# A change to a kernel

A Trainium2 kernel in raw Bass. Each change is traced through the code before it is run; then its result is given, and at the end why.

## The inputs

From the reference program:

~~~python
D_MODEL = 1024
BATCH = 1
SEQ = 1024
DEPTH = 1
N_HEADS = 8
HEAD_DIM = 64
N_KV_HEADS = 2
GROUP = N_HEADS // N_KV_HEADS
ATTN_WIDTH = N_HEADS * HEAD_DIM
KV_WIDTH = 2 * N_KV_HEADS * HEAD_DIM
N_NSA_BRANCHES = 3
CMP_BLOCK = 32
CMP_STRIDE = 16
CMP_HIDDEN = 64
SEL_BLOCK = 64
SEL_TOP_N = 16
WINDOW = 512
Q_BLOCK = 128
POOL_GROUPS = 4
POOL_GROUP_DIM = 128
POOL_WIDTH = POOL_GROUPS * POOL_GROUP_DIM
POOL_WINDOWS = (2, 4, 8, 16)
N_MIXERS = 2
D_FF = 4 * D_MODEL
IN_WIDTH = ATTN_WIDTH + N_NSA_BRANCHES * KV_WIDTH + N_NSA_BRANCHES * N_HEADS + POOL_WIDTH + N_MIXERS * D_MODEL
EPS = 1e-6
NEG = -1e30
FORCE = 1e6
kernel_name = "nsa_pool_gated_hybrid"
_drawn_inputs = setup_inputs
def setup_inputs(seed: int = 0) -> dict:
    key = jax.random.key(seed)
    ks = jax.random.split(key, 16)
    def nrm(k, shape, fan_in):
        return jax.random.normal(k, shape, jnp.float32) * (fan_in ** -0.5)
    def gain(k, shape):
        return 1.0 + 0.02 * jax.random.normal(k, shape, jnp.float32)
    return {
        "x": jax.random.normal(ks[0], (BATCH, SEQ, D_MODEL), jnp.float32),
        "norm1_g": gain(ks[1], (DEPTH, D_MODEL)),
        "w_in": nrm(ks[2], (DEPTH, D_MODEL, IN_WIDTH), D_MODEL),
        "cmp_pe": 0.02 * jax.random.normal(ks[3], (DEPTH, 2, CMP_BLOCK, HEAD_DIM), jnp.float32),
        "cmp_w1": nrm(ks[4], (DEPTH, 2, CMP_BLOCK, HEAD_DIM, CMP_HIDDEN), CMP_BLOCK * HEAD_DIM),
        "cmp_w2": nrm(ks[5], (DEPTH, 2, CMP_HIDDEN, HEAD_DIM), CMP_HIDDEN),
        "w_attn_proj": nrm(ks[6], (DEPTH, ATTN_WIDTH, D_MODEL), ATTN_WIDTH),
        "w_pool": nrm(ks[7], (DEPTH, POOL_GROUPS, POOL_GROUP_DIM, POOL_GROUP_DIM), POOL_GROUP_DIM),
        "pool_scale": gain(ks[8], (DEPTH, POOL_WIDTH)),
        "w_pool_proj": nrm(ks[9], (DEPTH, POOL_WIDTH, D_MODEL), POOL_WIDTH),
        "w_out": nrm(ks[10], (DEPTH, D_MODEL, D_MODEL), D_MODEL),
        "norm2_g": gain(ks[11], (DEPTH, D_MODEL)),
        "w_ff1": nrm(ks[12], (DEPTH, D_MODEL, D_FF), D_MODEL),
        "w_ff2": nrm(ks[13], (DEPTH, D_FF, D_MODEL), D_FF),
        "final_g": gain(ks[14], (D_MODEL,)),
    }
def setup_inputs(seed=0):
    import zlib
    import numpy as np
    out = dict(_drawn_inputs(seed))
    spreads = {}
    factors = {'norm1_g': 4.742,
     'cmp_pe': 200.0,
     'pool_scale': 18.338,
     'norm2_g': 13.312,
     'final_g': 23.653}
    for name, (base, spread) in spreads.items():
        noise = np.random.default_rng([zlib.crc32(name.encode()), seed]).standard_normal(out[name].shape)
        drawn = base * np.exp(spread * noise) if base else spread * noise
        out[name] = __import__('jax').numpy.asarray(drawn.astype(out[name].dtype))
    for name, factor in factors.items():
        out[name] = (out[name] * factor).astype(out[name].dtype)
    return out
~~~

## The kernel

This version passes the check below. Parts that the changes do not touch are left out, as marked.

~~~python
import concourse.bass as bass
from concourse import mybir
from contextlib import ExitStack
def hybrid_trunk(nc, x, norm1_g, w_in, cmp_pe, cmp_w1, cmp_w2, w_attn_proj, w_pool, pool_scale,
                 w_pool_proj, w_out, norm2_g, w_ff1, w_ff2, final_g, out):
    f32 = mybir.dt.float32
    f32r = mybir.dt.float32r
    ALU = mybir.AluOpType
    ACT = mybir.ActivationFunctionType
    P = 128
    S, D = x.shape[1], x.shape[2]
    KT = D // P
    TT = S // P
    HALF = 512
    FF = w_ff1.shape[2]
    HEADS, HD, GROUPS = 8, 64, 2
    GR = HEADS // GROUPS
    WIN_TILES = 512 // P
    NCMP, CSTRIDE, CBLOCK = 63, 16, 32
    CP = 64
    NEG = -1e30
    EPS = 1e-6
    O_GATE = HEADS * HD + 3 * 2 * GROUPS * HD
    O_POOL = O_GATE + 3 * HEADS
    O_MERGE = O_POOL + 512
    NG = 3 * HEADS
    PAD = 16
    U_POOL, U_GATE, U_KC, U_VC, U_KS, U_VS, U_KW, U_VW, U_Q = 0, 4, 5, 6, 7, 8, 9, 10, 11
    N1 = 15
    NZ = N1
    N3 = NZ + 2 * KT
    N4 = N3 + KT
    N5 = N4 + KT
    ROUNDS = FF // D
# ... lines 35 to 41 stand in the diff
    w_pp_u = w_pool_proj[0].rearrange("(k p) n -> p k n", p=P)
    w_out_u = w_out[0].rearrange("(k p) n -> p k n", p=P)
    w_ff1_u = w_ff1[0].rearrange("(k p) n -> p k n", p=P)
    w_ff2_u = w_ff2[0].rearrange("(k p) n -> p k n", p=P)
    ctx = ExitStack()
    with ctx:
        def sem(name):
            return ctx.enter_context(nc.semaphore(name))
        START = (nc.sbuf_base + 63) // 64 * 64
        END = nc.sbuf_usable_end
        cursor = [START]
        def size_of(shape):
            n = 4
            for d in shape[1:]:
                n *= d
            return (n + 31) // 32 * 32
        def place(name, shape, dt=f32):
            off = cursor[0]
# ... lines 60 to 70 stand in the diff
        g2, psc = gcol[:, 0:KT], gcol[:, KT:]
        qscale = place("qscale", [P, N1])
# ... lines 73 to 89 stand in the diff
        TW = place("TW", [P, (WIN_TILES + 1) * P])
        TC = place("TC", [P, TT, CP])
        REGION = cursor[0]
        ORDER = [7, 1, 6, 2, 5, 3, 4, 0]
        ITER = [(g, i) for g in range(GROUPS) for i in ORDER]
# ... lines 95 to 99 left out
        def n_row(i):
            return n_slc(i) + n_win(i) + CP
# ... lines 102 to 106 left out
        vC = place("vC", [CP, GROUPS, 2 * HD], f32r)
        QUERIES = cursor[0]
        qraw = place("qraw", [P, 2, GR, P])
        qh = place("qh", [P, 2, GR, P], f32r)
        ql = place("ql", [P, 2, GR, P], f32r)
        STAGE = cursor[0]
        PB.append(place("prob1", [P, GR, n_row(3)]))
# ... lines 114 to 125 stand in the diff
        assert after_x == QUERIES and cursor[0] <= STAGE
        cursor[0] = STAGE
        g1b = place("g1b", [P, D])
        sqj = place("sqj", [P, D])
        grow = place("grow", [KT + 4, P])
        g1row = place("g1row", [1, D])
        cursor[0] = REGION
        up = place("up", [P, 4, PAD + S])
        tA = place("tA", [P, PAD + S])
        tB = place("tB", [P, PAD + S])
        icnt = place("icnt", [P, 4, PAD])
        wp = place("wp", [P, 4, P])
        gate_t = place("gate_t", [P, TT * NG])
        assert cursor[0] <= after_x
        cursor[0] = STAGE
        stage = place("stage", [P, 2, S])
        ldA = place("ldA", [P, GROUPS, S])
        ldB = place("ldB", [P, GROUPS, S])
        gtd = place("gtd", [NG, S])
        pe2 = place("pe2", [P, 2, CBLOCK // 2])
        cb = place("cb", [HD, 2])
# ... lines 147 to 152 stand in the diff
        ohi = place("ohi", [P, 4, S], f32r)
        olo = place("olo", [P, 4, S], f32r)
        ylo = place("ylo", [P, 4, S], f32r)
        RAW = cursor[0]
        xT = place("xT", [P, KT, S])
        TAIL = cursor[0]
# ... lines 159 to 162 left out
        cursor[0] = QUERIES - size_of([P, 2, S])
        oraw = [None, place("oraw1", [P, 2, S])]
        oraw[0] = place("oraw0", [P, 2, S])
        assert RAW <= QUERIES - size_of([P, 2, S]) and cursor[0] <= TAIL
        cursor[0] = ARENA
        h2hi = place("h2hi", [P, KT, S], f32r)
        h2lo = place("h2lo", [P, KT, S], f32r)
        assert cursor[0] == RAW
        cursor[0] = TAIL
# ... lines 172 to 174 left out
        r2 = place("r2", [P, S])
        sqt = place("sqt", [P, HALF])
        sqa = place("sqa", [P, S])
        cursor[0] = ARENA
        gfb = place("gfb", [P, D])
        sqo = place("sqo", [P, D])
        ost = place("ost", [P, 2, D])
        psU = ctx.enter_context(nc.psum_tensor("psU", [P, 4, HALF], f32))
        psX = ctx.enter_context(nc.psum_tensor("psX", [P, 4, HALF], f32))
        psS0 = psU[:, 0:2, :].rearrange("p b n -> p (b n)")
        psS1 = psU[:, 2:4, :].rearrange("p b n -> p (b n)")
        proj = nc.dram_tensor("proj_scratch", [N1 * P, S], f32).ap()
        oscr = nc.dram_tensor("attn_scratch", [HEADS * HD, S], f32).ap()
        zscr = nc.dram_tensor("gate_scratch", [2 * D, S], f32).ap()
        x_in = [sem(f"x_in{t}") for t in range(TT)]
# ... lines 190 to 195 left out
        chain_p, chain_v = sem("chain_p"), sem("chain_v")
        ss_ready, rms_ready, rstd_ready = sem("ss_ready"), sem("rms_ready"), sem("rstd_ready")
# ... lines 198 to 201 left out
        u_in, pool_w_in, pooled = sem("u_in"), sem("pool_w_in"), sem("pooled")
        gate_in, vs_in, vw_in, ks_in, kw_in = sem("gate_in"), sem("vs_in"), sem("vw_in"), sem("ks_in"), sem("kw_in")
        icnt_ready, pad_ready = sem("icnt_ready"), sem("pad_ready")
        st_z = [sem("st_z0"), sem("st_z1")]
# ... lines 206 to 212 stand in the diff
        s_slc, s_win, m_slc, m_win = sem("s_slc"), sem("s_win"), sem("m_slc"), sem("m_win")
        nb_ready, exp_done, p_ready = sem("nb_ready"), sem("exp_done"), sem("p_ready")
        t_done, pt_hi, pt_lo, pv_done = sem("t_done"), sem("pt_hi"), sem("pt_lo"), sem("pv_done")
        o_half, o_ready = sem("o_half"), sem("o_ready")
        st_o = [sem("st_o0"), sem("st_o1")]
        o_in, yo_hi, yo_lo, z_ready = [sem("o_in0"), sem("o_in1")], sem("yo_hi"), sem("yo_lo"), sem("z_ready")
# ... lines 219 to 227 left out
        gf_in, fin_t, fin_ss, fin_rms, fin_r, fin_o = (sem("gf_in"), sem("fin_t"), sem("fin_ss"),
                                                             sem("fin_rms"), sem("fin_r"), sem("fin_o"))
# ... lines 230 to 249 left out
        def branch_cols(i):
            a, b = n_slc(i), n_slc(i) + n_win(i)
            return (0, a), (a, b), (b, b + CP)
# ... lines 253 to 258 left out
        def fin_bank(t):
            return (psU if t >= 6 else psX)[:, 2 * (t % 2):2 * (t % 2) + 2].rearrange("p b n -> p (b n)")
        def turn_bank(t, q):
            return (psX[:, q], psX[:, 2 + q], psU[:, 2 + q])[t % 3]
        block = ctx.enter_context(nc.Block())
        @block.sync
        def _(sp):
            def load(n, src, slot):
                sp.wait_ge(w_hi, n - 1)
                sp.wait_ge(w_lo, n - 1)
                sp.dma_start(wraw[:, slot], src).then_inc(w_raw[slot], 16)
            sp.dma_start(g1row[:], norm1_g).then_inc(g1_in, 16)
            for t in range(TT // 2):
                sp.dma_start(xt[:, t, :], x[0, t * P:(t + 1) * P, :]).then_inc(x_in[t], 16)
            sp.dma_start(wraw[:, 0], w_in_u[:, :, bass.ds(proj_col(0), P)]).then_inc(w_raw[0], 16)
            for t in range(TT // 2, TT):
                sp.dma_start(xt[:, t, :], x[0, t * P:(t + 1) * P, :]).then_inc(x_in[t], 16)
            sp.dma_start(wraw[:, 1], w_in_u[:, :, bass.ds(proj_col(1), P)]).then_inc(w_raw[1], 16)
# ... lines 277 to 283 stand in the diff
            def load_unit(n):
                if n < N1:
                    load(n, w_in_u[:, :, bass.ds(proj_col(n), P)], n % 2)
                elif n < N3:
# ... lines 288 to 291 left out
            def load_parts(n, slot, low, high):
                sp.wait_ge(w_hi, n - 1)
                sp.wait_ge(w_lo, n - 1)
                sp.dma_start(wraw[:, slot, 0:4], low).then_inc(w_raw[slot], 16)
                sp.dma_start(wraw[:, slot, 4:8], high).then_inc(w_raw[slot], 16)
# ... lines 297 to 301 left out
            def load_shifted(dst, unit, s):
                src = rows(unit).rearrange("(g d) t -> d g t", d=HD)
                sp.dma_start(dst[0:HD], src).then_inc(s, 16)
                sp.dma_start(dst[HD:P, :, 0:S - 1], src[:, :, 1:S]).then_inc(s, 16)
            def load_twice(dst, unit, s):
                src = rows(unit).rearrange("(g d) t -> d g t", d=HD)
                for side in range(2):
                    sp.dma_start(dst[side * HD:(side + 1) * HD], src).then_inc(s, 16)
            def load_q(it):
# ... lines 311 to 313 left out
                src = proj[U_Q * P + g * GR * HD:U_Q * P + (g + 1) * GR * HD, i * P:(i + 1) * P]
                for side in range(2):
                    sp.dma_start(qraw[side * HD:(side + 1) * HD, it % 2], src.rearrange("(r d) t -> d r t", d=HD)) \
# ... lines 317 to 319 left out
            for n in range(N1):
# ... lines 321 to 329 left out
                if n == U_KC:
                    sp.dma_start(gtd[:], rows(U_GATE)[0:NG]).then_inc(gate_in, 16)
# ... lines 332 to 335 left out
                if n == 9:
                    sp.wait_ge(misc, M_KHID)
                    sp.dma_start(ldA[:, 0], rows(U_VS)).then_inc(vs_in, 16)
                if n == 10:
                    sp.wait_ge(misc, M_VHID)
# ... lines 341 to 344 left out
                if n == 12:
                    sp.wait_ge(misc, N_MISC)
# ... lines 347 to 349 left out
                    sp.wait_ge(misc_ev, N_MISC)
# ... lines 351 to 374 left out
            def load_o(g):
                for s in range(2):
                    sp.wait_ge(st_o[s], 16 * (NIT // GROUPS // 2) * (g + 1))
# ... lines 378 to 390 left out
            load_o(0)
            sp.wait_ge(pv_done, first_block[NIT])
            load_x(0, True, 0)
            load_x(1, True, 1)
# ... lines 395 to 400 stand in the diff
            load_x(2, False, 0)
            load_ab(N3 + 3, (N3 + 1) % 2, 3)
            load_gates(1, False)
            with sp.Fori(1, KT // 2 - 1) as j:
# ... lines 405 to 429 left out
            def store_out(t):
                sp.wait_ge(fin_o, t + 1)
                sp.dma_start(out[0, t * P:(t + 1) * P, :], ost[:, t % 2]).then_inc(st_out[t % 2], 16)
            for i in range(HALVES):
                m = i % KT
                load(NL + i, w_ff2_u[:, KT * (ROUNDS - 1):KT * ROUNDS, m * P:(m + 1) * P], (NL + i) % 2)
                if i == 3:
                    sp.wait_ge(u_done, 2 * NL)
                    sp.dma_start(gfb[:], final_g.partition_broadcast(P)).then_inc(gf_in, 16)
                if i >= HALVES - TT // 2:
                    store_out(i - (HALVES - TT // 2))
            for t in range(TT // 2, TT):
                store_out(t)
            for s in range(2):
                sp.wait_ge(st_out[s], 16 * TT // 2)
        @block.gpsimd
        def _(pool):
            count = [0]
            def link(ins):
                count[0] += 1
                ins.then_inc(chain_p, 1)
                pool.wait_ge(chain_p, count[0])
            link(pool.memset(ident[:], 0.0))
            link(pool.affine_select(out=ident[:], in_=ident[:], compare_op=ALU.not_equal, fill=1.0, base=0,
# ... lines 454 to 456 left out
            link(pool.memset(qscale[:], 1.0))
# ... lines 458 to 463 left out
            pool.iota(T1[:], pattern=[[1, S]], base=-(S - P), channel_multiplier=-1,
# ... lines 465 to 467 left out
            link(pool.iota(TC[:], pattern=[[-P, TT], [CSTRIDE, CP]], base=CBLOCK - 1, channel_multiplier=-1,
                           allow_small_or_imprecise_dtypes=True))
            pool.affine_select(out=T1[:], in_=T1[:], compare_op=ALU.is_ge, fill=NEG, base=S - P,
                               pattern=[[-1, S]], channel_multiplier=1)
            link(pool.affine_select(out=TW[:], in_=TW[:], compare_op=ALU.is_ge, fill=NEG, base=WIN_TILES * P,
                                    pattern=[[-1, (WIN_TILES + 1) * P]], channel_multiplier=1))
            link(pool.affine_select(out=TC[:], in_=TC[:], compare_op=ALU.is_ge, fill=NEG, base=-(CBLOCK - 1),
                                    pattern=[[P, TT], [-CSTRIDE, CP]], channel_multiplier=1))
            link(pool.affine_select(out=TW[:, 0:P], in_=TW[:, 0:P], compare_op=ALU.is_gt, fill=NEG, base=0,
                                    pattern=[[1, P]], channel_multiplier=-1))
            link(pool.memset(TC[:, :, NCMP:CP], NEG))
            link(pool.memset(cvalid[:], 1.0))
            link(pool.affine_select(out=cvalid[:], in_=cvalid[:], compare_op=ALU.is_ge, fill=0.0, base=-(CBLOCK - 1),
                                    pattern=[[0, 1]], channel_multiplier=1))
            pool.wait_ge(xt_ready, TT)
# ... lines 483 to 485 left out
            link(pool.iota(icnt[:], pattern=[[0, 4], [1, PAD]], base=1, channel_multiplier=0,
# ... lines 487 to 490 left out
            pool.memset(chid[:, :, :, NCMP:CP], 0.0).then_inc(consts, 1)
            for n in range(NZ + 2, N3):
# ... lines 493 to 495 left out
                nc.gpsimd.tensor_tensor(wlo[:, n % 2], wraw[:, n % 2], whi[:, n % 2].bitcast(f32), ALU.subtract).then_inc(w_lo, 1)
            for m in range(KT):
                for h in range(2):
# ... lines 499 to 503 left out
                    else:
                        link(pool.tensor_tensor(sqt[:], xs, xs, ALU.mult))
                        pool.wait_ge(sq_sum, s)
                        pool.tensor_tensor(sqa[:, h * HALF:(h + 1) * HALF], sqa[:, h * HALF:(h + 1) * HALF], sqt[:],
                                           ALU.add).then_inc(sq_sum, 1)
                        pool.wait_ge(sq_sum, s + 1)
        @block.scalar
        def _(act):
            def split_hi(n, slot, raw_count, first=False, used=None):
# ... lines 513 to 515 left out
                nc.scalar.activation(whi[:, slot], wraw[:, slot], ACT.Copy).then_inc(w_hi, 1)
            def square(t):
# ... lines 518 to 522 left out
                nc.scalar.activation(sqj[:], xt[:, t, :], ACT.Square, accum_out=ssum[:, t:t + 1]).then_inc(ss_ready, 1)
            def root(t):
                act.wait_ge(ss_ready, t + 1)
                nc.scalar.activation(msq[:, t:t + 1], ssum[:, t:t + 1], ACT.Sqrt, scale=1.0 / D, bias=epsb[:]).then_inc(rms_ready, 1)
            def h_high(t):
                act.wait_ge(xt_ready, t + 1)
                for q in range(2):
                    nc.scalar.activation(ahi[:, 4 * q:4 * q + 4, t * P:(t + 1) * P],
                                         turn_bank(t, q).rearrange("p (k t) -> p k t", k=4), ACT.Copy).then_inc(h_hi, 1)
# ... lines 532 to 534 left out
            nc.scalar.activation(g1b[:], psU[:, 0:2].rearrange("p b n -> p (b n)"), ACT.Copy).then_inc(g1_ready, 1)
# ... lines 536 to 555 left out
            for t in range(5, TT):
                h_high(t)
            def evac_proj(n, slot, col, reuse=None):
                act.wait_ge(u_done, 2 * n + 1)
                if reuse is not None:
                    act.wait_ge(st_proj[slot], reuse)
# ... lines 562 to 567 stand in the diff
            def value_hi(s, vt, q):
                act.wait_ge(misc, s)
                ps = psX[:, (s - 1) % 4].rearrange("p (t g d) -> p t g d", t=4, g=GROUPS)
                nc.scalar.activation(vt[:, 4 * q:4 * q + 4, :, 0:HD], ps, ACT.Copy).then_inc(v_hi, 1)
            def key_hi(dst, src, s):
                act.wait_ge(s, 32)
                nc.scalar.activation(dst[:], src[:], ACT.Copy).then_inc(k_hi, 1)
            def query_hi(it):
# ... lines 576 to 578 left out
                nc.scalar.activation(qh[:, it % 2], qraw[:, it % 2], ACT.Copy).then_inc(q_hi, 1)
            for n in range(N1):
                if n:
                    split_hi(n + 1, (n + 1) % 2, raw_need(n + 1), used=3 if n == 1 else None)
                if n == N1 - 1:
# ... lines 584 to 592 stand in the diff
                    value_hi(M_VS + 1, vS, 1)
                    key_hi(kS, ldB, ks_in)
                if n == 12:
                    act.wait_ge(misc, M_GATE)
                    nc.scalar.activation(gate_t[:], psX[:, (M_GATE - 1) % 4, 0:TT * NG], ACT.Tanh, scale=0.5).then_inc(gate_tanh, 1)
                    value_hi(M_VW, vW, 0)
                    value_hi(M_VW + 1, vW, 1)
# ... lines 600 to 609 left out
            def prob_hi(B, kind):
                rows = CP if kind == "cmp" else P
# ... lines 612 to 614 left out
                nc.scalar.activation(pth[0:rows, B % 2], psX[0:rows, B % 2], ACT.Copy).then_inc(pt_hi, 1)
            def out_half(it):
# ... lines 617 to 619 left out
                nc.scalar.activation(otmp[:], psX[HD:P, 2], ACT.Copy).then_inc(o_half, 1)
            def gate_hi(q, h):
# ... lines 622 to 624 left out
                nc.scalar.activation(zst[:, h], psX[:, 3], ACT.Tanh, scale=0.5).then_inc(z_ready, 1)
# ... lines 626 to 651 left out
            def part_hi(dst, src):
                nc.scalar.activation(dst, src, ACT.Copy).then_inc(yo_hi, 1)
            split_hi(N3, N3 % 2, raw_need(N3))
            for h in range(2):
                part_hi(yhi[:, :, h * HALF:(h + 1) * HALF], yraw[:, :, h * HALF:(h + 1) * HALF])
# ... lines 657 to 662 left out
            act.wait_ge(yo_lo, 5)
            def mixed(m, u):
                act.wait_ge(xr_t, m + 1)
                nc.scalar.activation(xT[:, 0:4, bass.ds(P * m, P)],
                                     psX[:, 2 * u].rearrange("p (k t) -> p k t", k=4), ACT.Copy).then_inc(xT_a, 1)
                for h in range(2):
                    act.wait_ge(c_sum, 2 * m + h + 1)
                    nc.scalar.activation(ahi[:, bass.ds(m, 1), h * HALF:(h + 1) * HALF], ct[:, h:h + 1], ACT.Copy,
# ... lines 671 to 676 left out
            def out_evac(m):
                for h in range(2):
                    act.wait_ge(res[h], m + 1)
                    nc.scalar.activation(h2hi[:, bass.ds(m, 1), h * HALF:(h + 1) * HALF], xT[:, bass.ds(m, 1), h * HALF:(h + 1) * HALF],
                                         ACT.Copy, scale=g2[:, bass.ds(m, 1)]).then_inc(h2_hi, 1)
# ... lines 682 to 686 left out
            def up_evac(n, u, s, t):
# ... lines 688 to 690 left out
                for h in range(2):
                    act.wait_ge(rsq_ready, s + h + 1)
                    nc.scalar.activation(ahi[:, bass.ds(t, 1), h * HALF:(h + 1) * HALF], rsq[:, h:h + 1], ACT.Copy).then_inc(hid_hi, 1)
# ... lines 694 to 707 left out
            def square_f(t):
# ... lines 709 to 711 left out
                nc.scalar.activation(sqo[:], fin_bank(t), ACT.Square, accum_out=ssum[:, t:t + 1]).then_inc(fin_ss, 1)
            def root_f(t):
                act.wait_ge(fin_ss, t + 1)
                nc.scalar.activation(msq[:, t:t + 1], ssum[:, t:t + 1], ACT.Sqrt, scale=1.0 / D, bias=epsb[:]).then_inc(fin_rms, 1)
            for i in range(HALVES):
                if i + 1 < HALVES:
# ... lines 718 to 720 left out
                    nc.scalar.activation(whi[:, n % 2], wraw[:, n % 2], ACT.Copy).then_inc(w_hi, 1)
                if FIN_STEP <= i < FIN_STEP + TT // 2:
                    square_f(i - FIN_STEP)
                    root_f(i - FIN_STEP)
            for t in range(TT // 2, TT):
                square_f(t)
                if t > TT // 2:
                    root_f(t - 1)
            root_f(TT - 1)
        @block.vector
        def _(dve):
            count = [0]
            def link(ins):
                count[0] += 1
                ins.then_inc(chain_v, 1)
                dve.wait_ge(chain_v, count[0])
            def split_lo(n, slot):
                dve.wait_ge(w_hi, n + 1)
# ... lines 739 to 747 stand in the diff
                    dve.wait_ge(h_hi, 2 * t + q + 1)
                    last = nc.vector.tensor_tensor(alo[:, 4 * q:4 * q + 4, t * P:(t + 1) * P],
                                                   turn_bank(t, q).rearrange("p (k t) -> p k t", k=4),
                                                   ahi[:, 4 * q:4 * q + 4, t * P:(t + 1) * P].bitcast(f32), ALU.subtract)
# ... lines 752 to 779 left out
            def wait_misc():
                step[0] += 1
                dve.wait_ge(misc, step[0])
                return psX[:, (step[0] - 1) % 4]
            def pool_mix(k):
                cur, bufs = up[:, k], [tA, tB]
                for d in range(k + 1):
                    nxt = bufs[d % 2]
                    link(nc.vector.tensor_tensor(nxt[:, PAD:], cur[:, PAD:], cur[:, PAD - 2 ** d:PAD + S - 2 ** d], ALU.add))
# ... lines 789 to 791 left out
                link(nc.vector.tensor_scalar(dst[:, 2 * PAD:], cur[:, 2 * PAD:], 2.0 ** -(k + 1), None, ALU.mult))
                nc.vector.tensor_tensor(up[:, k, PAD:], dst[:, PAD:], up[:, k, PAD:], ALU.subtract).then_inc(pooled, 1)
                dve.wait_ge(pooled, k + 1)
            def take_y(s):
                k, h = s // 2, s % 2
                ps = wait_misc()
                nc.vector.tensor_scalar(yraw[:, k, h * HALF:(h + 1) * HALF], ps, psc[:, k:k + 1], None,
                                        ALU.mult).then_inc(misc_ev, 1)
            def value_lo(vt, q, count):
                ps = wait_misc().rearrange("p (t g d) -> p t g d", t=4, g=GROUPS)
                dve.wait_ge(v_hi, count)
                nc.vector.tensor_tensor(vt[:, 4 * q:4 * q + 4, :, HD:], ps, vt[:, 4 * q:4 * q + 4, :, 0:HD].bitcast(f32),
                                        ALU.subtract).then_inc(misc_ev, 1)
            def key_lo(b, dst, src):
                dve.wait_ge(k_hi, b + 1)
                nc.vector.tensor_tensor(dst[HD:P], src[HD:P], dst[HD:P].bitcast(f32), ALU.subtract).then_inc(k_ready, 1)
# ... lines 808 to 814 stand in the diff
                dve.wait_ge(gelu_tanh, b + 1)
                nc.vector.scalar_tensor_tensor(out=chid[:, b, :, 0:NCMP], in0=cz[:, 0:n2].rearrange("p (g c) -> p g c", g=GROUPS),
                                               scalar=1.0, in1=cu[:, b, 0:n2].rearrange("p (g c) -> p g c", g=GROUPS),
                                               op0=ALU.add, op1=ALU.mult).then_inc(misc_ev, 1)
            def compressed(b):
                ps = wait_misc()[:, 0:P]
                if b == 0:
                    link(nc.vector.tensor_scalar(kcs[:], ps, 0.5, None, ALU.mult))
                    link(nc.vector.tensor_copy(kC[:].rearrange("p g c -> p (g c)"), kcs[:]))
                    nc.vector.tensor_tensor(kC[HD:P].rearrange("p g c -> p (g c)"), kcs[HD:P],
                                            kC[HD:P].rearrange("p g c -> p (g c)").bitcast(f32), ALU.subtract).then_inc(misc_ev, 1)
                else:
                    link(nc.vector.tensor_scalar(kcs[0:CP], ps[0:CP], 0.5, None, ALU.mult))
                    kv = kcs[0:CP].rearrange("c (g d) -> c g d", g=GROUPS)
                    link(nc.vector.tensor_copy(vC[:, :, 0:HD], kv))
                    nc.vector.tensor_tensor(vC[:, :, HD:], kv, vC[:, :, 0:HD].bitcast(f32), ALU.subtract).then_inc(misc_ev, 1)
# ... lines 831 to 833 left out
            for n in range(N1):
# ... lines 835 to 840 left out
                if n == 0:
                    dve.wait_ge(pad_ready, 1)
                    nc.vector.reciprocal(icnt[:], icnt[:]).then_inc(icnt_ready, 1)
# ... lines 844 to 847 left out
                    pool_mix(1)
                if n == 6:
                    ps = wait_misc()
                    nc.vector.tensor_copy(pe2[:].rearrange("p b j -> p (b j)"), ps[:, 0:CBLOCK]).then_inc(misc_ev, 1)
# ... lines 852 to 858 stand in the diff
                    hidden(0)
                if n == 9:
                    compressed(0)
                    hidden(1)
# ... lines 863 to 872 left out
                if n == 12:
                    wait_misc()
                    dve.wait_ge(gate_tanh, 1)
                    link(nc.vector.tensor_scalar(gates[:].rearrange("p t h b -> p (t h b)"), gate_t[:], 1.0, 0.5, ALU.add, ALU.mult))
                    nc.vector.tensor_scalar(gates[:, 0, :, 0:1], gates[:, 0, :, 0:1], cvalid[:, 0:1], None, ALU.mult).then_inc(misc_ev, 1)
# ... lines 878 to 881 left out
            def maxima(it, r):
# ... lines 883 to 893 left out
                nc.vector.tensor_tensor_reduce(out=row[:, r, 0:a], in0=psS0[:, 0:a], in1=T1[:, S - a:S], scale=1.0, scalar=-3e38,
                                               op0=ALU.add, op1=ALU.max, accum_out=mx[:, it % 2, r, 0:1]).then_inc(m_slc, 1)
                dve.wait_ge(s_win, e + 1)
                nc.vector.tensor_tensor_reduce(out=row[:, r, a:b], in0=psS1[:, 0:b - a], in1=TW[:, (WIN_TILES + 1) * P - (b - a):],
                                               scale=1.0, scalar=-3e38, op0=ALU.add, op1=ALU.max, accum_out=mx[:, it % 2, r, 1:2])
                nc.vector.tensor_tensor_reduce(out=row[:, r, b:b + CP], in0=psS1[:, b - a:b - a + CP], in1=TC[:, i], scale=1.0,
                                               scalar=-3e38, op0=ALU.add, op1=ALU.max, accum_out=mx[:, it % 2, r, 2:3]).then_inc(m_win, 1)
                dve.wait_ge(m_win, e + 1)
                nc.vector.tensor_scalar(nb[:, it % 2, r], mx[:, it % 2, r], -2.0 ** -(head + 1), None, ALU.mult).then_inc(nb_ready, 1)
            def weights(it, r):
# ... lines 904 to 908 left out
                link(nc.vector.reciprocal(w, esum[:, it % 2, r]))
                nc.vector.tensor_tensor(w[:, 0:2], gates[:, i, head, 1:3], w[:, 0:2], ALU.mult)
                link(nc.vector.tensor_tensor(w[:, 2:3], gates[:, i, head, 0:1], w[:, 2:3], ALU.mult))
# ... lines 912 to 914 left out
            def prob_lo(B, kind):
                rows = CP if kind == "cmp" else P
                dve.wait_ge(pt_hi, B + 1)
                nc.vector.tensor_tensor(ptl[0:rows, B % 2], psX[0:rows, B % 2], pth[0:rows, B % 2].bitcast(f32),
                                        ALU.subtract).then_inc(pt_lo, 1)
            def out_sum(it):
# ... lines 921 to 923 left out
                nc.vector.tensor_tensor(ostg[:, it % 2], psX[0:HD, 2], otmp[:], ALU.add).then_inc(o_ready, 1)
# ... lines 925 to 948 left out
            def part_lo(dst, src, hi, count):
                dve.wait_ge(yo_hi, count)
                nc.vector.tensor_tensor(dst, src, hi.bitcast(f32), ALU.subtract).then_inc(yo_lo, 1)
            dve.wait_ge(w_lo, N3)
            split_lo(N3, N3 % 2)
            for h in range(2):
                cols = slice(h * HALF, (h + 1) * HALF)
                part_lo(ylo[:, :, cols], yraw[:, :, cols], yhi[:, :, cols], h + 1)
# ... lines 957 to 962 left out
            def mix(n, m, u):
                dve.wait_ge(xr_t, m + 1)
                nc.vector.tensor_copy(xT[:, 4:8, bass.ds(P * m, P)],
                                      psX[:, 2 * u + 1].rearrange("p (k t) -> p k t", k=4)).then_inc(xT_v, 1)
                for h in range(2):
                    dve.wait_ge(u_done, 2 * n + h + 1)
                    dve.wait_ge(mg_in[h], 16 * (m + 1))
                    nc.vector.scalar_tensor_tensor(out=mt[:, 0], in0=mg[:, h, 0], scalar=1.0, in1=psU[:, 2 * h], op0=ALU.add,
                                                   op1=ALU.mult)
                    nc.vector.scalar_tensor_tensor(out=mt[:, 1], in0=mg[:, h, 1], scalar=1.0, in1=psU[:, 2 * h + 1], op0=ALU.add,
                                                   op1=ALU.mult).then_inc(ab_read, 1)
                    dve.wait_ge(ab_read, 2 * m + h + 1)
                    nc.vector.tensor_tensor(ct[:, h], mt[:, 0], mt[:, 1], ALU.add).then_inc(c_sum, 1)
                    dve.wait_ge(c_sum, 2 * m + h + 1)
                for h in range(2):
                    cols = slice(h * HALF, (h + 1) * HALF)
                    dve.wait_ge(c_hi, 2 * m + h + 1)
                    nc.vector.scalar_tensor_tensor(out=alo[:, bass.ds(m, 1), cols], in0=ct[:, h:h + 1], scalar=0.5,
                                                   in1=ahi[:, bass.ds(m, 1), cols].bitcast(f32), op0=ALU.mult,
# ... lines 982 to 988 left out
            dve.wait_ge(xT_a, TT)
            dve.wait_ge(xT_v, TT)
            def out_evac(n, u, m, s):
                for h in range(2):
                    dve.wait_ge(u_done, 2 * n + h + 1)
                    cols = slice(h * HALF, (h + 1) * HALF)
                    nc.vector.tensor_tensor(xT[:, bass.ds(m, 1), cols], psU[:, 2 * u + h:2 * u + h + 1],
                                            xT[:, bass.ds(m, 1), cols], ALU.add).then_inc(res[h], 1)
# ... lines 997 to 1007 left out
            def up_evac(s, c, t):
# ... lines 1009 to 1011 left out
                for h in range(2):
                    dve.wait_ge(hid_hi, s + h + 1)
                    nc.vector.tensor_tensor(alo[:, bass.ds(t, 1), h * HALF:(h + 1) * HALF], rsq[:, h:h + 1],
                                            ahi[:, bass.ds(t, 1), h * HALF:(h + 1) * HALF].bitcast(f32), ALU.subtract).then_inc(hid_lo, 1)
                dve.wait_ge(hid_lo, s + 2)
            def down_evac(n, u, m, s):
                for h in range(2):
# ... lines 1019 to 1022 left out
                    nc.vector.tensor_tensor(xT[:, bass.ds(m, 1), cols], xT[:, bass.ds(m, 1), cols], f2t[:, h:h + 1], ALU.add).then_inc(res[h], 1)
            def norm2_factor():
                for h in range(2):
                    cols = slice(h * HALF, (h + 1) * HALF)
                    dve.wait_ge(ms_done, h + 1)
                    link(nc.vector.tensor_scalar(r2[:, cols], psX[:, h], 1.0 / D, EPS, ALU.mult, ALU.add))
                    nc.vector.reciprocal(r2[:, cols], r2[:, cols]).then_inc(r2_ready, 1)
# ... lines 1030 to 1048 left out
                    down(j)
            mlp_round(0, first=True)
            with dve.Fori(1, ROUNDS - 1) as r:
                mlp_round(r)
# ... lines 1053 to 1063 stand in the diff
                cols = slice(h * HALF, (h + 1) * HALF)
                if i + 1 < HALVES:
                    split_lo(NL + i + 1, (NL + i + 1) % 2)
                dve.wait_ge(u_done, 2 * NL + i + 1)
                nc.vector.tensor_tensor(f2t[:, i % 2], psU[:, i % 4], r2[:, cols], ALU.mult).then_inc(mul_r2, 1)
                dve.wait_ge(mul_r2, 2 * KT * (ROUNDS - 1) + i + 1)
                nc.vector.tensor_tensor(xT[:, m, cols], xT[:, m, cols], f2t[:, i % 2], ALU.add).then_inc(res[h], 1)
                if i == FIN_STEP:
                    dve.wait_ge(gf_in, 16)
                if FIN_STEP <= i < FIN_STEP + TT // 2:
                    result(i - FIN_STEP)
            for t in range(TT // 2, TT):
                if t > TT // 2:
                    result(t - 1)
            result(TT - 1)
        @block.tensor
        def _(pe):
            def three(ps, slot, k, w, hi, lo, cols, start, stop):
                nc.tensor.matmul(ps, whi[:, slot, w], hi[:, k, cols], start=start, stop=False)
                nc.tensor.matmul(ps, whi[:, slot, w], lo[:, k, cols], start=False, stop=False)
                return nc.tensor.matmul(ps, wlo[:, slot, w], hi[:, k, cols], start=False, stop=stop)
# ... lines 1085 to 1100 left out
            def turn_x(t):
# ... lines 1102 to 1104 left out
                for k in range(KT):
                    last = nc.tensor.transpose(turn_bank(t, k // 4)[:, (k % 4) * P:(k % 4 + 1) * P], xt[:, t, k * P:(k + 1) * P], ident[:])
                last.then_inc(xt_ready, 1)
            for t in range(TT // 2):
                turn_x(t)
            pe.wait_ge(w_lo, 1)
            pe.wait_ge(h_lo, TT // 2)
            part(0, 0, 2, 0, ahi, alo, 0)
            turn_x(4)
            part(0, 2, 4, 0, ahi, alo, 0)
# ... lines 1115 to 1117 left out
            part(0, 4, KT, 0, ahi, alo, 0)
# ... lines 1119 to 1121 left out
            part(0, 0, 2, 1, ahi, alo, 2)
            turn_x(7)
            part(0, 2, KT, 1, ahi, alo, 2)
            def proj_before(n, peeled):
                def before(h, k):
                    if k == 0:
                        pe.wait_ge(h_lo, 4 * (h + 1))
                        if peeled >= 2:
                            pe.wait_ge(ev[h], n - 1)
# ... lines 1131 to 1143 stand in the diff
                last.then_inc(misc, 1)
            def encodings_hidden():
# ... lines 1146 to 1160 stand in the diff
                b = bank()
                if br == 0:
                    last = nc.tensor.matmul(b[:, 0:GROUPS * CP], cw2[:, 0], chid[:, 0].rearrange("p g c -> p (g c)"), start=True, stop=True)
                else:
                    for g in range(GROUPS):
                        last = nc.tensor.matmul(b[0:CP, g * HD:(g + 1) * HD], chid[:, 1, g], cw2[:, 1, 0:HD], start=True, stop=True)
                last.then_inc(misc, 1)
            def pool_product(k, h):
                if h == 0:
                    pe.wait_ge(pooled, k + 1)
                nc.tensor.matmul(bank(), wp[:, k], up[:, k, PAD + h * HALF:PAD + (h + 1) * HALF], start=True, stop=True).then_inc(misc, 1)
            def value_turn(src, s, q):
# ... lines 1173 to 1175 left out
                for t in range(4):
                    last = nc.tensor.transpose(b[:, t * P:(t + 1) * P], src[:, (4 * q + t) * P:(4 * q + t + 1) * P], ident[:])
                last.then_inc(misc, 1)
            def gate_turn():
                pe.wait_ge(gate_in, 16)
                b = bank()
                for t in range(TT):
                    last = nc.tensor.transpose(b[:, t * NG:(t + 1) * NG], gtd[:, t * P:(t + 1) * P], ident[0:NG, 0:NG])
                last.then_inc(misc, 1)
            for n in range(N1):
                if n < 2:
                    pe.wait_ge(gain_ready, 1)
                    part(1, 0, KT, n, ahi, alo, 2 * n, proj_before(n, n))
                else:
                    unit(n, n % 2, ahi, alo, 2 * (n % 2), proj_before(n, n))
# ... lines 1191 to 1199 left out
                if n == 10:
                    compressed(1)
                    assert step[0] == M_CMP
# ... lines 1203 to 1205 left out
                if n == 11:
                    for s in range(4, 8):
                        pool_product(s // 2, s % 2)
                    assert step[0] == M_POOL
# ... lines 1210 to 1215 left out
            assert step[0] == N_MISC, step[0]
            def scores(it, r):
# ... lines 1218 to 1237 left out
                nc.tensor.matmul(psS1[:, w:w + CP], qh[:, s, r], kC[:, g], start=True, stop=False)
                nc.tensor.matmul(psS1[:, w:w + CP], ql[:, s, r], kC[:, g], start=False, stop=True).then_inc(s_win, 1)
            def turn(it, B, kind, kb):
# ... lines 1241 to 1243 left out
                width = CP if kind == "cmp" else P
                col = prob_col(i, kind, kb)
                for r in range(GR):
                    last = nc.tensor.transpose(psX[0:width, B % 2, r * P:(r + 1) * P], PB[it % 2][:, r, col:col + width], ident[:])
                last.then_inc(t_done, 1)
            def values(it, B, kind, kb):
# ... lines 1250 to 1255 left out
                rows = CP if kind == "cmp" else P
                nc.tensor.matmul(psX[:, 2], v, pth[0:rows, B % 2], start=first, stop=False)
                nc.tensor.matmul(psX[:, 2], v, ptl[0:rows, B % 2], start=False, stop=final).then_inc(pv_done, 1)
            def gates(q, lo, hi):
                n, slot = NZ + q, (NZ + q) % 2
                for h, k in [divmod(c, KT) for c in range(lo, hi)]:
# ... lines 1262 to 1265 left out
                    last = three(psX[:, 3], slot, k, k, ahi, alo, slice(h * HALF, (h + 1) * HALF), k == 0, k == KT - 1)
                    if k == KT - 1:
                        last.then_inc(u_done, 1)
            pe.wait_ge(misc_ev, N_MISC)
# ... lines 1270 to 1299 left out
            def mixers(n, slot, m, t_slot, peeled):
# ... lines 1301 to 1308 left out
                for k in range(KT):
                    last = nc.tensor.transpose(psX[:, 2 * t_slot + k // 4, (k % 4) * P:(k % 4 + 1) * P], xr[:, t_slot, k * P:(k + 1) * P], ident[:])
# ... lines 1311 to 1315 left out
                def attention_part(h):
                    for k in range(4):
                        if peeled == 0 and k % 2 == 0:
                            pe.wait_ge(yo_lo, 3 if k == 0 else 4 + h)
                        last = three(psU[:, 2 * h], slot, k, k, ohi, olo, slice(h * HALF, (h + 1) * HALF), k == 0, k == 3)
                    last.then_inc(u_done, 1)
                if peeled == 0:
                    for h in range(2):
                        pe.wait_ge(yo_lo, h + 1)
# ... lines 1325 to 1346 left out
            for u in range(2):
                unit(N4 + u, (N4 + u) % 2, ahi, alo, 2 * u, out_before(u, True))
            with pe.Fori(1, KT // 2) as j:
                for u in range(2):
                    unit(N4 + u + 2 * j, (N4 + u) % 2, ahi, alo, 2 * u, out_before(2 * j + u, False))
# ... lines 1352 to 1369 left out
            def norm2_sums():
                pe.wait_ge(sq_sum, 2 * KT)
                for h in range(2):
                    nc.tensor.matmul(psX[:, h], ones[:], sqa[:, h * HALF:(h + 1) * HALF], start=True, stop=True).then_inc(ms_done, 1)
# ... lines 1374 to 1387 left out
            def last_turn(t):
                pe.wait_ge(res[t // (TT // 2)], KT * (ROUNDS + 1))
# ... lines 1390 to 1431 left out
~~~

## The check

Each version is built for the chip and then run in the instruction-level simulator with its race detector on. The run must end, and the outputs must be finite and agree with the reference within bounds. A version can fail by a data race, a semaphore race, a deadlock, NaN or inf, wrong values, a read of memory that it has not written, or a refusal by the build. The simulator fills memory that was never written with NaN and refuses most reads of bytes that still belong to an earlier tile.

## Change 1, to the kernel above

~~~diff
--- before.py
+++ after.py
@@ -35,7 +35,7 @@
     NL = N5 + 2 * KT * ROUNDS - KT
     HALVES = 2 * KT
     FIN_STEP = KT + 1
-    M_KHID, M_VHID, M_CMP, M_POOL, M_VS, M_GATE, M_VW, N_MISC = 3, 5, 6, 14, 15, 17, 18, 19
+    M_BIAS, M_KHID, M_VHID, M_CMP, M_POOL, M_VS, M_GATE, M_VW, N_MISC = 2, 3, 5, 6, 14, 15, 17, 18, 19
     GELU_C = 0.7978845608028654
     w_in_u = w_in[0].rearrange("(k p) n -> p k n", p=P)
     w_ap_u = w_attn_proj[0].rearrange("(k p) n -> p k n", p=P)
@@ -60,11 +60,6 @@
             cursor[0] += size_of(shape)
             assert cursor[0] <= END, (name, cursor[0] - END)
             return nc.alloc_sbuf_tensor_at(name, shape, dt, offset=off)
-        wraw = place("wraw", [P, 2, KT, P])
-        whi = place("whi", [P, 2, KT, P], f32r)
-        wlo = place("wlo", [P, 2, KT, P], f32r)
-        ahi = place("ahi", [P, KT, S], f32r)
-        alo = place("alo", [P, KT, S], f32r)
         ident = place("ident", [P, P])
         ones = place("ones", [P, P])
         gcol = place("gcol", [P, KT + 4])
@@ -73,17 +68,23 @@
         ssum = place("ssum", [P, TT])
         msq = place("msq", [P, TT])
         epsb = place("epsb", [P, 1])
-        rstd = place("rstd", [P, TT])
         gates = place("gates", [P, TT, HEADS, 3])
         cvalid = place("cvalid", [P, 1])
         mx = place("mx", [P, 2, GR, 3])
         nb = place("nb", [P, 2, GR, 3])
         esum = place("esum", [P, 2, GR, 3])
         rs = place("rs", [P, 2, GR, 3])
+        kC = place("kC", [P, GROUPS, CP], f32r)
+        cursor[0] = (cursor[0] + 4095) // 4096 * 4096
+        wraw = place("wraw", [P, 2, KT, P])
+        whi = place("whi", [P, 2, KT, P], f32r)
+        wlo = place("wlo", [P, 2, KT, P], f32r)
+        ahi = place("ahi", [P, KT, S], f32r)
+        alo = place("alo", [P, KT, S], f32r)
         ARENA = cursor[0]
+        assert ARENA % 4096 == 0
         kS = place("kS", [P, GROUPS, S], f32r)
         kW = place("kW", [P, GROUPS, S], f32r)
-        kC = place("kC", [P, GROUPS, CP], f32r)
         vS = place("vS", [P, TT, GROUPS, 2 * HD], f32r)
         vW = place("vW", [P, TT, GROUPS, 2 * HD], f32r)
         T1 = place("T1", [P, S])
@@ -114,12 +115,13 @@
         pth = place("pth", [P, 2, GR * P], f32r)
         ptl = place("ptl", [P, 2, GR * P], f32r)
         otmp = place("otmp", [HD, GR * P])
+        yraw = place("yraw", [P, 4, S])
+        GATE_STAGE = cursor[0]
         zst = place("zst", [P, 2, HALF])
-        yraw = place("yraw", [P, 4, S])
         cursor[0] = REGION
         xt = place("xt", [P, TT, D])
         after_x = cursor[0]
-        cw1 = place("cw1", [P, 2, CBLOCK // 2, HD])
+        cw1 = place("cw1", [P, 2, CSTRIDE // 2, 2, HD])
         cw2 = place("cw2", [HD, 2, 2 * HD])
         pet = place("pet", [CBLOCK // 2, 2, 2 * HD])
         chid = place("chid", [HD, 2, GROUPS, CP])
@@ -141,13 +143,16 @@
         stage = place("stage", [P, 2, S])
         ldA = place("ldA", [P, GROUPS, S])
         ldB = place("ldB", [P, GROUPS, S])
-        gtd = place("gtd", [NG, S])
         pe2 = place("pe2", [P, 2, CBLOCK // 2])
         cb = place("cb", [HD, 2])
         cu = place("cu", [HD, 2, P])
         cv = place("cv", [HD, P])
         cz = place("cz", [HD, P])
+        cbh = place("cbh", [HD, 4])
         kcs = place("kcs", [P, P])
+        assert cursor[0] <= GATE_STAGE - size_of([P, 4, S])
+        cursor[0] = GATE_STAGE
+        gtd = place("gtd", [NG, S])
         cursor[0] = ARENA
         yhi = place("yhi", [P, 4, S], f32r)
         ohi = place("ohi", [P, 4, S], f32r)
@@ -206,7 +211,7 @@
         cw_in, kc_in, vc_in = sem("cw_in"), sem("kc_in"), sem("vc_in")
         misc, misc_ev = sem("misc"), sem("misc_ev")
         k_hi, v_hi, gate_tanh = sem("k_hi"), sem("v_hi"), sem("gate_tanh")
-        gelu_arg, gelu_tanh = sem("gelu_arg"), sem("gelu_tanh")
+        half_b, gelu_arg, gelu_tanh = sem("half_b"), sem("gelu_arg"), sem("gelu_tanh")
         k_ready = sem("k_ready")
         q_in = [sem("q_in0"), sem("q_in1")]
         q_hi, q_lo = sem("q_hi"), sem("q_lo")
@@ -277,7 +282,9 @@
             for lo, src in ((0, norm2_g), (KT, pool_scale)):
                 gain_rows = src[0].rearrange("(k p) -> k p", p=P)
                 sp.dma_start(grow[lo:lo + gain_rows.shape[0]], gain_rows).then_inc(const_in, 16)
-            sp.dma_start(cw1[:], cmp_w1[0].rearrange("b (j l) d h -> (l d) b j h", l=2)).then_inc(cw_in, 16)
+            for s in range(2):
+                for b in range(2):
+                    sp.dma_start(cw1[:, b, :, s], cmp_w1[0][b, s * CSTRIDE:(s + 1) * CSTRIDE].rearrange("(j l) d h -> (l d) j h", l=2)).then_inc(cw_in, 16)
             sp.dma_start(cw2[:, :, 0:HD], cmp_w2[0].rearrange("b h e -> h b e")).then_inc(cw_in, 16)
             sp.dma_start(cw2[:, :, HD:], cmp_w2[0].rearrange("b h e -> h b e")).then_inc(cw_in, 16)
             sp.dma_start(pet[:], cmp_pe[0].rearrange("b (j l) d -> j b (l d)", l=2)).then_inc(cw_in, 16)
@@ -395,6 +402,7 @@
             store_o(NIT - 1)
             load_o(1)
             load_ab(N3 + 2, N3 % 2, 2)
+            sp.wait_ge(yo_lo, 2)
             load_gates(0, True)
             for h in range(2):
                 store_z(2 * KT - 1, h)
@@ -562,6 +570,13 @@
                 nc.scalar.activation(stage[:, slot, 0:HALF], psU[:, 2 * slot], ACT.Copy, scale=qscale[:, col]).then_inc(ev[0], 1)
             act.wait_ge(consts, 2)
             act.wait_ge(xs_ready, TT)
+            def late_half_of_bias():
+                act.wait_ge(misc, M_BIAS)
+                nc.scalar.activation(cbh[:], psX[HD:P, (M_BIAS - 1) % 4, 0:4], ACT.Copy).then_inc(half_b, 1)
+            def late_half_of(b):
+                s = (M_KHID, M_VHID)[b]
+                act.wait_ge(misc, s)
+                nc.scalar.activation(cz[:], psX[HD:P, (s - 1) % 4, 0:P], ACT.Copy).then_inc(half_b, 1)
             def gelu_tanh_of(b):
                 act.wait_ge(gelu_arg, b + 1)
                 nc.scalar.activation(cz[:, 0:GROUPS * NCMP], cv[:, 0:GROUPS * NCMP], ACT.Tanh, scale=GELU_C).then_inc(gelu_tanh, 1)
@@ -584,9 +599,13 @@
                     query_hi(0)
                     query_hi(1)
                 evac_proj(n, n % 2, slice(n, n + 1), 16 * (n // 2) if n >= 2 else None)
+                if n == 7:
+                    late_half_of_bias()
                 if n == 8:
+                    late_half_of(0)
                     gelu_tanh_of(0)
                 if n == 9:
+                    late_half_of(1)
                     gelu_tanh_of(1)
                 if n == 11:
                     value_hi(M_VS, vS, 0)
@@ -739,9 +758,9 @@
                 nc.vector.tensor_tensor(wlo[:, slot], wraw[:, slot], whi[:, slot].bitcast(f32), ALU.subtract).then_inc(w_lo, 1)
             def normalize(t):
                 dve.wait_ge(rms_ready, t + 1)
-                nc.vector.reciprocal(rstd[:, t:t + 1], msq[:, t:t + 1]).then_inc(rstd_ready, 1)
+                nc.vector.reciprocal(msq[:, t:t + 1], msq[:, t:t + 1]).then_inc(rstd_ready, 1)
                 dve.wait_ge(rstd_ready, t + 1)
-                nc.vector.scalar_tensor_tensor(out=xt[:, t, :], in0=xt[:, t, :], scalar=rstd[:, t:t + 1], in1=g1b[:],
+                nc.vector.scalar_tensor_tensor(out=xt[:, t, :], in0=xt[:, t, :], scalar=msq[:, t:t + 1], in1=g1b[:],
                                                op0=ALU.mult, op1=ALU.mult).then_inc(xs_ready, 1)
             def h_low(t):
                 for q in range(2):
@@ -808,7 +827,12 @@
             n2 = GROUPS * NCMP
             def hidden(b):
                 ps = wait_misc()
-                link(nc.vector.tensor_scalar(cu[:, b, 0:n2], ps[0:HD, 0:n2], cb[:, b:b + 1], None, ALU.add))
+                dve.wait_ge(half_b, b + 2)
+                link(nc.vector.scalar_tensor_tensor(out=cu[:, b, 0:n2].rearrange("p (g c) -> p g c", g=GROUPS),
+                                                    in0=ps[0:HD, 0:P].rearrange("p (g c) -> p g c", g=GROUPS)[:, :, 0:NCMP],
+                                                    scalar=cb[:, b:b + 1],
+                                                    in1=cz[:].rearrange("p (g c) -> p g c", g=GROUPS)[:, :, 1:CP],
+                                                    op0=ALU.add, op1=ALU.add))
                 link(nc.vector.tensor_tensor(cv[:, 0:n2], cu[:, b, 0:n2], cu[:, b, 0:n2], ALU.mult))
                 link(nc.vector.tensor_scalar(cv[:, 0:n2], cv[:, 0:n2], 0.044715, 1.0, ALU.mult, ALU.add))
                 nc.vector.tensor_tensor(cv[:, 0:n2], cv[:, 0:n2], cu[:, b, 0:n2], ALU.mult).then_inc(gelu_arg, 1)
@@ -852,7 +876,8 @@
                     pool_mix(2)
                 if n == 7:
                     ps = wait_misc()
-                    nc.vector.tensor_copy(cb[:], ps[0:HD, 0:2]).then_inc(misc_ev, 1)
+                    dve.wait_ge(half_b, 1)
+                    nc.vector.tensor_tensor(cb[:], ps[0:HD, 0:4:2], cbh[:, 1:4:2], ALU.add).then_inc(misc_ev, 1)
                     pool_mix(3)
                 if n == 8:
                     dve.wait_ge(consts, 3)
@@ -1053,11 +1078,11 @@
             mlp_round(ROUNDS - 1, last=True)
             def result(t):
                 dve.wait_ge(fin_rms, t + 1)
-                nc.vector.reciprocal(rstd[:, t:t + 1], msq[:, t:t + 1]).then_inc(fin_r, 1)
+                nc.vector.reciprocal(msq[:, t:t + 1], msq[:, t:t + 1]).then_inc(fin_r, 1)
                 dve.wait_ge(fin_r, t + 1)
                 if t >= 2:
                     dve.wait_ge(st_out[t % 2], 16 * (t // 2))
-                nc.vector.scalar_tensor_tensor(out=ost[:, t % 2], in0=fin_bank(t), scalar=rstd[:, t:t + 1], in1=gfb[:],
+                nc.vector.scalar_tensor_tensor(out=ost[:, t % 2], in0=fin_bank(t), scalar=msq[:, t:t + 1], in1=gfb[:],
                                                op0=ALU.mult, op1=ALU.mult).then_inc(fin_o, 1)
             for i in range(HALVES):
                 m, h = i % KT, i // KT
@@ -1131,13 +1156,14 @@
                 return before
             step = [0]
             J = CBLOCK // 2
+            JS = CSTRIDE // 2
             def bank():
                 if step[0] >= 4:
                     pe.wait_ge(misc_ev, step[0] - 3)
                 step[0] += 1
                 return psX[:, (step[0] - 1) % 4]
             def encodings():
-                pe.wait_ge(cw_in, 64)
+                pe.wait_ge(cw_in, 16 * 7)
                 b = bank()
                 for br in range(2):
                     last = nc.tensor.transpose(b[:, br * J:(br + 1) * J], pet[:, br], ident[0:J, 0:J])
@@ -1146,15 +1172,17 @@
                 pe.wait_ge(misc_ev, 1)
                 b = bank()
                 for br in range(2):
-                    for j in range(J):
-                        last = nc.tensor.matmul(b[0:HD, br:br + 1], cw1[:, br, j], pe2[:, br, j:j + 1], start=(j == 0), stop=(j == J - 1))
+                    for j in range(JS):
+                        last = nc.tensor.matmul(b[:, 2 * br:2 * br + 2], cw1[:, br, j].rearrange("p s h -> p (s h)"), pe2[:, br, j:J:JS],
+                                                start=(j == 0), stop=(j == JS - 1))
                 last.then_inc(misc, 1)
             def hidden(br, src, s):
                 pe.wait_ge(s, 32)
                 b = bank()
-                for j in range(J):
-                    rhs = src[:, :, 2 * j:2 * j + CSTRIDE * (NCMP - 1) + 1:CSTRIDE]
-                    last = nc.tensor.matmul(b[0:HD, 0:GROUPS * NCMP], cw1[:, br, j], rhs, start=(j == 0), stop=(j == J - 1))
+                for j in range(JS):
+                    rhs = src[:, :, 2 * j:2 * j + CSTRIDE * (CP - 1) + 1:CSTRIDE]
+                    last = nc.tensor.matmul(b[:, 0:GROUPS * CP], cw1[:, br, j].rearrange("p s h -> p (s h)"), rhs,
+                                            start=(j == 0), stop=(j == JS - 1))
                 last.then_inc(misc, 1)
             def compressed(br):
                 pe.wait_ge(misc_ev, step[0])
~~~

### Trace

1. Hunks in order.
- M_BIAS = 2 is added.
- wraw, whi, wlo, ahi, alo move behind the small tiles; rstd goes; kC moves out of the arena; ARENA is rounded to 4096.
- yraw and zst swap; GATE_STAGE is named; cw1 becomes [P,2,8,2,64].
- gtd moves to GATE_STAGE; cbh [64,4] is new.
- Semaphore half_b is new.
- Four cw1 loads replace one (cw_in).
- SP waits `yo_lo, 2` before load_gates(0, True).
- ACT gains late_half_of_bias and late_half_of (psX, cbh, cz, half_b).
- normalize and result use msq in place.
- DVE hidden and the bias step add two halves.
- PE encodings_hidden and hidden emit 128 output partitions over 8 steps.

2. cw1 loads. For s, b, rows 16s to 16s+15 become partition 64l+d, index j, so cw1[p,b,j,s,h] holds tap 16s+2j+l. Destination [128,8,64] matches the source, and (l d) has one stride of 64. Increments: 4 + 2 + 1 = 7 DMAs, 112, matching `pe.wait_ge(cw_in, 16 * 7)`. Full total, so no partial count is read. Closed.

3. Bias arithmetic. `pe2[:, br, j:J:JS]` gives columns 0,8 for j=0, 3,11 for j=3 and 7,15 for j=7. Output row 64s+h, column 2br+s' is weight half s against encoding half s'. The wanted sum is (s=0, columns 0,2) plus (s=1, columns 1,3): exactly `ps[0:HD, 0:4:2]` and `cbh[:, 1:4:2]`. The br=1 start clears bits of a bank whose br=0 group has already stopped, so data survives, as the Trainium skill's PSUM page states. Closed.

4. Hidden arithmetic and bounds. `2 * j + CSTRIDE * (CP - 1) + 1` at j=7 is 1023, so the last index is 1022, 64 elements per group. The upper half of the source is written by `dst[HD:P, :, 0:S - 1]`, columns 0 to 1022; column 1023 is never read. Block c needs first half at chunk c and second half at chunk c+1: in0 takes c 0 to 62, in1 takes 1 to 63. All 128 columns of cz are written. Only in0 is in PSUM, within the limit of one PSUM tensor input. cu is 126 = 2 x 63. Closed.

5. Does ACT read the right step? encodings is step 1, encodings_hidden 2, hidden(0) 3, compressed(0) 4, hidden(1) 5. ACT waits misc 2, 3, 5 and reads banks 1, 2, 0, the same as wait_misc. half_b counts 1, 2, 3; DVE waits 1, then b+2 = 2, 3. misc_ev follows the half_b wait, so PE cannot reuse a bank ACT still reads. ACT reads partitions 64-127 and DVE 0-63, and DVE starts after ACT anyway, so no collision.

6. Can late_half_of(1) overwrite cz while DVE still reads tanh of b=0? ACT waits only misc 5. PE reaches step 5 after compressed(0), which waits `pe.wait_ge(misc_ev, step[0])` with step 3, and that increment belongs to the DVE instruction reading cz. Ordered. Within one b, tanh rewrites cz after gelu_arg, which follows the linked DVE read. Closed.

7. Deadlock from the ACT waits? At n=8 and 9 ACT already waited gelu_arg, itself behind misc 3 and 5. At n=7 DVE waits misc 2 at the same loop trip; ACT has by then issued split_hi(8) and evacuated unit 7, and unit 8 needs no more than those of ACT (`ev[h], n - 1`). PE's placement of encodings_hidden is left out, but anything DVE can wait for at that trip ACT can too. No cycle visible.

8. rstd into msq. ACT writes msq[t], DVE inverts it after rms_ready, waits rstd_ready, and uses it. root_f writes again after fin_ss, long after ACT's `xs_ready, TT`. In result, fin_rms and fin_r order the same pair. Closed.

9. Layout, offsets from ARENA. kS, kW, vS, vW 32768, T1 4096, TW 2560, TC 2048: REGION = 41472, after_x = QUERIES = 74240, STAGE = 86528. RAW = 65536 ≤ 74240 - 8192 = 66048, so the assertion holds by 512. oraw ends 82432, below TAIL 98304. n_slc is left out; with full causal tiles prob1 is 17408, then pth, ptl, otmp end at 114176, yraw ends at GATE_STAGE 130560, zst and gtd end at 134656.
Staging: 86528 + 24576 + 128 + 32 + 1024 + 512 + 512 + 32 + 512 = 113856 ≤ 114176. Passes.

10. Space at the top. Small tiles including kC: 512+512+64+64+32+32+32+768+32+4x96+512 = 2944. Old top: START + 2464 + 90112 + 135168 = START + 227744. New top, if START ≤ 1152: 4096 + 90112 + 134656 = 228864, under 224 KiB = 229376. START and END are not printed. The old kernel fitting puts END near 229376, so a refusal is possible but not shown.

11. New aliases. cu, cv, cz, cbh, kcs now lie under ptl and otmp. prob_lo and out_half run behind PE's `pe.wait_ge(misc_ev, N_MISC)`, after every step that reads them. gtd shares bytes with zst: gate_turn is step 17 and ACT waits `misc, M_GATE` before any gate_hi. yraw at 114176 starts after kcs, so take_y does not strike staging. Moving kC out leaves ohi exactly over vS and vW. Closed.

12. Who now lands on yraw? Most of the tiles at TAIL are in left-out lines. With xr and mg of 8192 each, the second ends at 114688, 512 bytes into yraw; mt and ct follow. SP's `yo_lo, 2` before load_gates(0, True) means both DVE part_lo reads of yraw finished, and DVE first waited yo_hi for ACT's reads. mt and ct are written in mix behind u_done, which needs PE's yo_lo waits. If xr lay in mg's place, load_x would precede the wait; the tile order is not printed, and the wait's position points to mg.

13. Can that wait hang SP, since store_z(2 * KT - 1) comes after it? load_ab(N3+2), already issued, is by its load_parts form behind w_lo N3+1, so split_lo(N3) is done. The y parts come next on DVE and need only ACT's two part_hi, directly after split_hi(N3) in the printed code. Neither needs the last store_z. zst no longer lies under mg, so the late store is safe. Closed.

14. Forecast. No fault is established. The riskiest new access is the gate load over the head of yraw, closed by `sp.wait_ge(yo_lo, 2)`; next is cz reuse, closed by compressed's misc_ev wait. Residual doubt rests on unprinted TAIL order and END.

Verdict before the run: it passes the check (chance of passing: 85 in 100).

### Result

The version passed the check. It also gave the right result on a Trainium2 chip.

## Why change 1 passed

A near version failed with a data race:

~~~text
RaceCondition: Single-core race (core 0)
WRITE(yraw_85) without proper synchronization with prior op READ(kcs_112) which is DVE instruction #97, but this WRITE is only synchronized with DVE instructions through #96.
Prior Instruction I-2862 : DVE TensorTensor wait:S[chain_v]>=24 out=[dt.float32r@vC_77_set+64:[[256, 64], [128, 2], [1, 64]]] in=[dt.float32@kcs_112_set:[[128, 64], [1, 128]], dt.float32@vC_77_set:[[256, 64], [128, 2], [1, 64]]] op=AluOpType.subtract  update:S[misc_ev]++1
[cut]
~~~

From that version to this one:

~~~diff
--- before.py
+++ after.py
@@ -117,4 +117,5 @@
         otmp = place("otmp", [HD, GR * P])
         yraw = place("yraw", [P, 4, S])
+        GATE_STAGE = cursor[0]
         zst = place("zst", [P, 2, HALF])
         cursor[0] = REGION
@@ -143,5 +144,4 @@
         ldA = place("ldA", [P, GROUPS, S])
         ldB = place("ldB", [P, GROUPS, S])
-        gtd = place("gtd", [NG, S])
         pe2 = place("pe2", [P, 2, CBLOCK // 2])
         cb = place("cb", [HD, 2])
@@ -151,4 +151,7 @@
         cbh = place("cbh", [HD, 4])
         kcs = place("kcs", [P, P])
+        assert cursor[0] <= GATE_STAGE - size_of([P, 4, S])
+        cursor[0] = GATE_STAGE
+        gtd = place("gtd", [NG, S])
         cursor[0] = ARENA
         yhi = place("yhi", [P, 4, S], f32r)
~~~

The layout decides it. In `take_y`, DVE writes yraw after `compressed(1)` reads kcs, and no wait orders that pair. The read's misc_ev is the sixth increment. The product for the second `take_y` is step 8, whose `bank()` waits only for misc_ev 4. Disjoint bytes are therefore the only protection.

Offsets are from ARENA, taking prob1 as 17408 bytes (`n_slc` is left out). yraw starts at 114176. With gtd at GATE_STAGE, kcs occupies 113344 to 113856. `assert cursor[0] <= GATE_STAGE - size_of([P, 4, S])` keeps the staging tiles below yraw.

The near version left gtd, 4096 bytes, ahead of kcs, which then lay at 117440 to 117952. That is inside yraw's first row, in the half that likely `take_y(1)` writes. The message names exactly this pair: I-2862, the vC subtraction reading kcs, and a yraw write synchronized only through DVE #96. In the earlier kernel zst stood between otmp and yraw, so kcs fell under zst instead.

The deciding rule comes from the message: the checker wants a wait or an explicit drain even between two DVE instructions. The Trainium skill measures unsafe read-after-write on that engine, but not this write-after-read. The near version's behaviour on the chip is not shown.

The trace in hindsight. The forecast was right. Step 11 decided it with "yraw at 114176 starts after kcs, so take_y does not strike staging", using step 9's sum of 113856, which recounts correctly. It did not say that nothing else orders the pair, and step 14 ranked other accesses as riskiest. No conclusion proves false here. One phrase in step 13 does not hold on the sizes of steps 9 and 12: in the kernel above, zst began 114688 bytes past ARENA, where mg ended, so "zst no longer lies under mg" describes an overlap that was not there before. The late store is safe either way. Step 9 rested on left-out `n_slc`, step 12 on the unprinted TAIL order, step 10 on unprinted START and END, and step 7 on the unseen place of encodings_hidden. The result settles that the space suffices, that no deadlock arises and that the checker finds no race in the gate loads.

To carry over. When tiles that share an arena are reordered, recompute in bytes which staging tiles fall under each early-written tile. For every new overlap find a wait or an explicit drain, even when both accesses are on the Vector engine.
